# A change to a kernel

A Trainium2 kernel in raw Bass. Each change is traced through the code before it is run; then its result is given, and at the end why.

## The inputs

From the reference program:

~~~python
D_MODEL = 1024
BATCH = 1
SEQ = 512
DEPTH = 1
HEAD_DIM = 64
A_HEADS = 8
A_Q_RANK = 256
A_V_LATENT = 128
IDX_HEADS = 8
IDX_DIM = 64
B_HEADS = 8
D_FF = 2816
MAX_TOPK = 256
Q_BLOCK = 128
ROPE_THETA = 10000.0
EPS = 1e-6
A_WIDTH = A_HEADS * HEAD_DIM
B_WIDTH = B_HEADS * HEAD_DIM
IN_SPLITS = (A_Q_RANK, HEAD_DIM, A_V_LATENT, IDX_DIM, IDX_HEADS,
             B_WIDTH, B_WIDTH, B_WIDTH, D_MODEL, D_MODEL)
IN_COLS = sum(IN_SPLITS)
RET_HEADS = 8
RET_DK = 64
RET_DV = 128
DN_HEADS = 8
DN_DK = 128
DN_DV = 128
CHUNK = 128
SHORT_CONV = 4
FFN_CONV = 3
ROPE_BASE = 10000.0
GN_EPS = 1e-5
RET_QK = RET_HEADS * RET_DK
RET_V = RET_HEADS * RET_DV
DN_QK = DN_HEADS * DN_DK
DN_V = DN_HEADS * DN_DV
SPLITS = (RET_QK, RET_QK, RET_V, RET_V, DN_QK, DN_QK, DN_V, DN_V, DN_HEADS, DN_HEADS, D_MODEL, D_MODEL)
D_IN = sum(SPLITS)
DN_CONV_CH = 2 * DN_QK + DN_V
_drawn_inputs = setup_inputs
def setup_inputs(seed=0):
    out = dict(first_inputs(seed))
    for name, value in second_inputs(seed + 1).items():
        if name != "x":
            out[name + "_2"] = value
    return out
def setup_inputs(seed=0):
    import zlib
    import numpy as np
    out = dict(_drawn_inputs(seed))
    spreads = {}
    factors = {'g_ffn1': 3.939,
     'g_mix': 3.41,
     'g_cq': 6.108,
     'g_q_a': 8.0,
     'g_k_a': 8.0,
     'g_ffn2': 5.961,
     'ret_norm_g_2': 31.368,
     'dn_norm_g_2': 34.552,
     'ffn_conv_b_2': 64.0,
     'g_mix_2': 4.381,
     'g_ffn_2': 8.0}
    for name, (base, spread) in spreads.items():
        noise = np.random.default_rng([zlib.crc32(name.encode()), seed]).standard_normal(out[name].shape)
        drawn = base * np.exp(spread * noise) if base else spread * noise
        out[name] = __import__('jax').numpy.asarray(drawn.astype(out[name].dtype))
    for name, factor in factors.items():
        out[name] = (out[name] * factor).astype(out[name].dtype)
    return out
~~~

## The kernel

This version passes the check below. Parts that the changes do not touch are left out, as marked.

~~~python
import functools
import itertools
import math
import numpy as np
import concourse.bass as bass
from concourse import mybir
F32 = mybir.dt.float32
F32R = mybir.dt.float32r
I32 = mybir.dt.int32
ALU = mybir.AluOpType
ACT = mybir.ActivationFunctionType
AX = mybir.AxisListType
# ... lines 13 to 27 left out
NAMES = ['x', 'positions', 'g_ffn1', 'w1_gate', 'w1_up', 'w1_down', 'g_mix', 'w_in', 'g_cq', 'w_uq_a', 'w_q_idx',
# ... lines 29 to 32 left out
def two_blocks_kernel(nc, A, out):
# ... lines 34 to 44 left out
    raw = at("raw", [P, 2, 2048])
    wh = at("wh", [P, 2, 2048], F32R)
# ... lines 47 to 77 left out
    w_in = [sem("w_in0"), sem("w_in1")]
    w_hi = sem("w_hi")
    w_lo = sem("w_lo")
    w_used = sem("w_used")
# ... lines 82 to 84 left out
    EH = slice(1024, 2048)
# ... lines 86 to 99 left out
    def load(sp, u, slot, pieces):
        if not isinstance(u, int) or u >= 2:
            sp.wait_ge(w_lo, u - 1)
        for dst, src in pieces:
            sp.dma_start(dst, src).then_inc(w_in[slot], 16)
    def panel(sp, u, w, k0, nk, c0):
        dst = raw[:, u % 2, 0:nk * 512].rearrange("p (k c) -> p k c", k=nk)
# ... lines 107 to 109 left out
    def panel_parts(w, s, k0, c0):
        dst = raw[:, s, :].rearrange("p (k c) -> p k c", k=4)
        src = w[k0 * P:(k0 + 4) * P, c0:c0 + 512].rearrange("(k p) c -> p k c", p=P)
        return [(dst[:, k:k + 1], src[:, k:k + 1]) for k in range(4)]
    def up_parts(wg, wu, s):
        dst = raw[:, s, :].rearrange("p (k c) -> p k c", k=4)
# ... lines 116 to 125 left out
    def early_act(act, stage):
        for s in range(2):
            act.wait_ge(e_in[s], 32 * (EARLY.index(stage) + 1))
            act.activation(wh[:, s, EH], raw[:, s, EH], ACT.Copy).then_inc(e_hi, 1)
    def early_pool(pool, stage):
        for s in range(2):
            pool.wait_ge(e_hi, 2 * EARLY.index(stage) + s + 1)
            pool.tensor_tensor(wl[:, s, EH], raw[:, s, EH], wh[:, s, EH].bitcast(F32), ALU.subtract).then_inc(e_lo, 1)
    def await_early(pe, stage):
        pe.wait_ge(e_lo, 2 * EARLY.index(stage) + 2)
    def round_unit(act, u, slot, half_u, size=2048):
        act.wait_ge(w_in[slot], 32 * (half_u + 1))
        if not isinstance(u, int) or u >= 2:
            act.wait_ge(w_used, u - 1)
        nc.scalar.activation(wh[:, slot, 0:size], raw[:, slot, 0:size], ACT.Copy).then_inc(w_hi, 1)
    def rounds(act, u, n, size=2048):
        for j in range(u, u + n):
            round_unit(act, j, j % 2, j // 2, size)
    def lo_unit(pool, u, slot, size=2048):
        pool.wait_ge(w_hi, u + 1)
        for c in range(0, size, 1024):
            part = slice(c, c + 1024)
            ins = nc.gpsimd.tensor_tensor(wl[:, slot, part], raw[:, slot, part], wh[:, slot, part].bitcast(F32), ALU.subtract)
# ... lines 149 to 156 left out
    def unit_T(pe, u, slot, bank, k0, nk, mh, ml, first, last, ready=None, asides={}):
        pe.wait_ge(w_lo, u + 1)
        W, L = (x[:, slot, 0:nk * 512].rearrange("p (k c) -> p k c", k=nk) for x in (wh, wl))
# ... lines 160 to 167 left out
        ins.then_inc(w_used, 1)
        return ins
    def unit_N(pe, u, bank, k0, nk, sh, sl, first, last, ready=None, free=None, asides={}):
        pe.wait_ge(w_lo, u + 1)
        W, L = (x[:, u % 2, 0:nk * 512].rearrange("p (k c) -> p k c", k=nk) for x in (wh, wl))
# ... lines 173 to 185 left out
        ins.then_inc(w_used, 1)
# ... lines 187 to 201 left out
    def start_act_queue(act):
# ... lines 203 to 211 left out
        act.dma_start(wi_raw[:, :, :], A['w_in'][0, :, 512:520].rearrange("(k p) c -> p k c", p=P)).then_inc(late_in, 16)
# ... lines 213 to 294 left out
    def norm_act(act, n, g, u, cols):
        sq, rstd = nscr[n][:, 0:2, :], nscr[n][:, 3, :]
        size = 1024 if n else 2048
        rounds(act, u, 1, size)
        for k in range(KD):
            act.wait_ge(x_ready, KD * n + k + 1)
            act.activation(h_hi[:, k, :], xT[:, k, :], ACT.Copy, scale=gain(g, k)).then_inc(hi_ready, 1)
            if k == 3:
                rounds(act, u + 1, 1, size)
# ... lines 304 to 307 left out
        rounds(act, u + 2, 1)
# ... lines 309 to 313 left out
    def scaled_high(act, n, k, u):
        act.wait_ge(hf_ready, HF_DONE[n] + k + 1)
        act.wait_ge(w_used, u + 3 + k // 4)
# ... lines 317 to 357 left out
    def up_sp(sp, f, wg, wu):
        u0 = U[f"up{f}"]
        def step(i, s):
            dst = raw[:, s, :].rearrange("p (k c) -> p k c", k=4)
# ... lines 362 to 366 left out
        if f == 0:
            step(0, 0)
            start_sp(sp)
            step(0, 1)
# ... lines 371 to 373 left out
        with sp.Fori(1, STEPS) as i:
            for s in range(2):
                step(i, s)
# ... lines 377 to 381 left out
    def up_pe(pe, f):
        u0, b0, n = U[f"up{f}"], STEPS * f, 2 * f
        def step(i, bank, fresh=None, asides={}):
# ... lines 385 to 388 left out
        step(0, 0, (h_ready, H_DONE[n]), {7: lambda: norm_pe(pe, n, False)})
        pe.wait_ge(sd_ready, n + 1)
        step(1, 4)
        out = up_set if f < 2 else up_ev
        pe.wait_ge(out, b0 + 1)
        step(2, 0)
        with pe.Fori(1, STEPS // 2) as pair:
            for i, bank in ((2 * pair + 1, 4), (2 * pair + 2, 0)):
                pe.wait_ge(out, b0 + i - 1)
                step(i, bank)
    def up_act(act, f, aside=None):
# ... lines 400 to 420 left out
        rounds(act, u0 + 3, 1)
        evac(0, 0)
        rounds(act, u0 + 4, 1)
# ... lines 424 to 436 left out
    def up_dve(dve, f, aside=None):
        u0, b0, n = U[f"up{f}"], STEPS * f, 2 * f
        rstd = nscr[n][:, 3, :]
        def step(j, bank, par):
            dve.wait_ge(w_used, u0 + 2 * j + 2)
# ... lines 442 to 462 left out
        step(0, 0, 0)
        if aside:
            aside(dve)
        with dve.Fori(0, STEPS // 2) as pair:
            i = 2 * pair + 1
            step(i, 4, 1)
            step(i + 1, 0, 0)
# ... lines 470 to 488 left out
    def down_sp(sp, stage, w, steps, following=None):
        u0 = U[stage]
        def step(i):
            for s in range(2):
                pieces = [(raw[:, s, c:c + 512], w[bass.ds((2 * i + s) * P, P), c:c + 512]) for c in (0, 512)]
                load(sp, u0 + 2 * i + s, s, pieces)
        step(0)
        if following:
            sp.wait_ge(w_hi, u0 + 1)
            early_sp(sp, following)
        with sp.Fori(1, steps) as i:
            step(i)
    def half_of(i):
        return slice(1024 * (i % 2), 1024 * (i % 2) + 1024)
    def last_down_sp(sp, w):
        u0 = U["dn2"]
        def step(i, odd):
            for s in range(2):
                u = u0 + 2 * i + s
                sp.wait_ge(w_lo, u - 3 if odd or not isinstance(i, int) else u - 1)
                for c in (0, 512):
                    c1 = 1024 * odd + c
                    sp.dma_start(raw[:, s, c1:c1 + 512], w[bass.ds((2 * i + s) * P, P), c:c + 512]).then_inc(
                        (e_in if odd else w_in)[s], 16)
        step(0, 0)
        sp.wait_ge(w_hi, u0 + 1)
        with sp.Fori(0, STEPS // 2) as pair:
            step(2 * pair + 1, 1)
            step(2 * pair + 2, 0)
    def last_down_act(act, before):
        u0 = U["dn2"]
        def rnd(pair, odd):
            for s in range(2):
                u = u0 + 2 * (2 * pair + 2 - odd) + s
                act.wait_ge((e_in if odd else w_in)[s], 32 * (len(EARLY) + pair + 1 if odd else u0 // 2 + pair + 2))
                act.wait_ge(w_used, u - 3)
                act.activation(wh[:, s, half_of(odd)], raw[:, s, half_of(odd)], ACT.Copy).then_inc(w_hi, 1)
# ... lines 526 to 531 left out
    def last_down_pool(pool):
        u0 = U["dn2"]
        def low(u, s, odd):
            pool.wait_ge(w_hi, u + 1)
            pool.tensor_tensor(wl[:, s, half_of(odd)], raw[:, s, half_of(odd)], wh[:, s, half_of(odd)].bitcast(F32),
# ... lines 537 to 543 left out
    def down_act(act, stage, steps, before=None):
# ... lines 545 to 572 left out
    def down_pe(pe, stage, order, steps, mh, ml, ready, banks, free):
        u0 = U[stage]
        def step(i, first=False, last=False):
# ... lines 576 to 579 left out
            for s, n in itertools.product(range(2), range(KD)):
# ... lines 581 to 585 left out
                ins = mm3(PS[:, m, :], wh[:, s, m * P:(m + 1) * P], wl[:, s, m * P:(m + 1) * P],
# ... lines 587 to 589 left out
                if n == KD - 1:
                    ins.then_inc(w_used, 1)
                elif last and s == 1:
                    ins.then_inc(dn_done, 1)
        step(0, first=True)
        with pe.Fori(1, steps - 1) as i:
            step(i)
        step(steps - 1, last=True)
    def residual(dve, stage, order, steps, scale, m):
        if m < KD - 1:
            dve.wait_ge(dn_done, (KD - 1) * order + m + 1)
        else:
            dve.wait_ge(w_used, U[stage] + 2 * steps)
# ... lines 603 to 653 left out
    fl_mm, fl_ev = sem("fl_mm"), sem("fl_ev")
# ... lines 655 to 663 left out
        a = r1[:, 0:n].rearrange("p (t h d) -> p t h d", t=NT, h=heads)
        b = r2[:, 0:n].rearrange("p (t h d) -> p t h d", t=NT, h=heads)
        x1, x2 = src[:, :, :, 0:32], src[:, :, :, 32:64]
        v = nc.vector
        v.tensor_tensor(a, x1, c, ALU.mult)
        link(v.tensor_tensor(b, x2, s, ALU.mult))
        link(v.tensor_tensor(dst[:, :, :, 0:32], a, b, ALU.subtract))
        v.tensor_tensor(a, x1, s, ALU.mult)
        link(v.tensor_tensor(b, x2, c, ALU.mult))
        return v.tensor_tensor(dst[:, :, :, 32:64], a, b, ALU.add)
    um = U["merge1"]
    GATES, JOBS = 2 * KD, 4 * KD
    AHEAD, STICK, LATE = 4, ((4, 8, 2, 4), (2, 8, 2, 4), (2, 8, 2, 4), (2, 8, 2, 4)), 2
    SPARSE = 4 * [2, 1, 2, 1, 2] + [2, 1, 2, 1, 2, 1, 1, 2, 1, 1, 1, 1] + [4, 4, 8, 4, 12]
    STEPS1 = [8 + AHEAD + sum(sum(s) for s in STICK) + LATE] + SPARSE
    SPARE = {2: 6, 10: 5, 12: 5, 14: 5}
    at_mm = {"n": 0}
    def products(j):
        return 8 if j < GATES else 4
    def unit_of(j):
        return um + (j // 2 if j < GATES else GATES // 2 + (j - GATES) // 4)
    def ends_unit(j):
        return j + 1 == JOBS or unit_of(j + 1) != unit_of(j)
    def bank_of(j):
        if j < GATES:
            return SPARE.get(j, 7)
        return (0, 1, 7)[(j - GATES) % 3] if j < GATES + KD else 2 + (j - GATES - KD) % 5
    def job_done(j):
        if ends_unit(j):
            return w_used, unit_of(j) + 1
        return fl_mm, sum(not ends_unit(i) for i in range(j + 1))
    def ended(step):
        a, b = sum(STEPS1[:step]), sum(STEPS1[:step + 1])
        ends = list(itertools.accumulate(products(j) for j in range(JOBS)))
        return [j for j in range(JOBS) if a < ends[j] <= b]
    def fill(pe, n):
        for _ in range(n):
            at_mm["n"] += 1
            ends = list(itertools.accumulate(products(j) for j in range(JOBS)))
            j = next(j for j in range(JOBS) if ends[j] >= at_mm["n"])
            k = at_mm["n"] - 1 - (ends[j] - products(j))
            u = unit_of(j)
            if k == 0:
                if j == 0 or ends_unit(j - 1):
                    pe.wait_ge(w_lo, u + 1)
                before = [i for i in range(min(j, GATES)) if bank_of(i) == bank_of(j)]
                if j < GATES and before:
                    pe.wait_ge(fl_ev, before[-1] + 1)
                if j == GATES:
                    pe.wait_ge(b_lo, 4)
                    pe.wait_ge(a_lg, 8 * NT)
                if j == GATES + 2:
                    pe.wait_ge(fl_ev, GATES)
                if GATES + 3 <= j < GATES + KD:
                    pe.wait_ge(g_mul, j - GATES - 2)
                if j == GATES + KD:
                    pe.wait_ge(a_ylo, 8)
                if j >= GATES + KD + 5:
                    pe.wait_ge(g_mul, j - GATES - 4)
            if j < GATES:
                c, cols, mh, ml = j % 2, HALF, h_hi, h_lo
            else:
                c, cols, (mh, ml) = j % 4, 512, ((yb_hi, yb_lo) if j < GATES + KD else (ya_hi, ya_lo))
            at_k = slice(k * cols + c * P, k * cols + (c + 1) * P)
            ins = mm3(PS[:, bank_of(j), :], wh[:, u % 2, at_k], wl[:, u % 2, at_k], mh[:, k, :], ml[:, k, :],
                      k == 0, k == products(j) - 1)
            if k == products(j) - 1:
                if ends_unit(j):
                    ins.then_inc(w_used, 1)
                else:
                    ins.then_inc(fl_mm, 1)
    def gate_copy(eng, copy, j):
        eng.wait_ge(*job_done(j))
        if j >= 2:
            eng.wait_ge(fl_out[j % 2], 16 * (j // 2))
        copy((stage_b if j < 10 else stage_a)[:, j % 2, :], PS[:, bank_of(j), :]).then_inc(fl_ev, 1)
    def act_copy(dst, src):
        return nc.scalar.activation(dst, src, ACT.Copy)
    def gate_out(act, step):
        for j in ended(step):
# ... lines 744 to 761 stand in the diff
            u = um + v
            if v < GATES // 2:
                dst = raw[:, u % 2, :].rearrange("p (k c) -> p k c", k=KD)
                c0 = (3080 if v < 4 else 2056) + HALF * (v % 4)
                src = w[:, c0:c0 + HALF].rearrange("(k p) c -> p k c", p=P)
                load(sp, u, u % 2, [(dst[:, 0:4], src[:, 0:4]), (dst[:, 4:KD], src[:, 4:KD])])
            else:
                panel(sp, u, A['w_o_b' if v < 10 else 'w_o_a'][0], 0, 4, 512 * (v % 2))
            if 2 <= v < 3 + GATES // 2:
                for j in range(max(2 * v - 5, 0), min(2 * v - 3, GATES)):
                    sp.wait_ge(fl_ev, j + 1)
                    sp.dma_start(gates[j], (stage_b if j < 10 else stage_a)[:, j % 2, :]).then_inc(fl_out[j % 2], 16)
            if v == 7:
                for par in range(2):
                    sp.wait_ge(fl_out[par], 8 * KD)
                sp.wait_ge(b_pv, 4)
                for n in range(2):
                    sp.dma_start(sig_b[:, 4 * n:4 * n + 4, :], gates[4 * n:4 * n + 4].rearrange("k p t -> p k t")).then_inc(g_in, 16)
        for par in range(2):
            sp.wait_ge(fl_out[par], 8 * GATES)
        sp.wait_ge(a_lg, 8 * NT)
        for n in range(2):
            sp.dma_start(sig_a[:, 4 * n:4 * n + 4, :],
                         gates[KD + 4 * n:KD + 4 * n + 4].rearrange("k p t -> p k t")).then_inc(g_in, 16)
    def mid1_sp(sp):
        w = A['w_in'][0]
        for u, c0 in ((u1, 0), (u1 + 2, 520), (u1 + 6, 1032), (u1 + 8, 1544)):
            if u == u1 + 6:
                panel(sp, u1 + 4, A['w_uq_a'][0], 0, 2, 0)
                panel(sp, u1 + 5, A['w_q_idx'][0], 0, 2, 0)
                parts = panel_parts(w, 0, 0, c0)
                for dst, src in parts[2:4]:
                    sp.dma_start(dst, src).then_inc(k_in, 16)
                load(sp, u, 0, parts[0:2])
                panel(sp, u + 1, w, 4, 4, c0)
                continue
            if u == u1:
                for s in range(2):
                    load(sp, u + s, s, panel_parts(w, s, 4 * s, c0)[0:2])
                continue
            panel(sp, u, w, 0, 4, c0)
            panel(sp, u + 1, w, 4, 4, c0)
    def mid1_pool(pool):
        pool.wait_ge(x_ready, KD * 2)
        pool.memset(negone[:, :], -1.0)
        pool_link(pool.memset(lower[:, :], 0.0))
        pool.affine_select(out=negtri[:, :], in_=negone[:, :], compare_op=ALU.is_ge, fill=0.0, base=0,
                           pattern=[[-1, P]], channel_multiplier=1)
        pool.affine_select(out=lower[:, :], in_=lower[:, :], compare_op=ALU.is_ge, fill=NEG, base=0,
                           pattern=[[-1, P]], channel_multiplier=1).then_inc(m1_consts, 1)
        pool.wait_ge(late_in, 32)
        fold_gain(pool, wi_g, fold_i, wi_raw, 8, G_MIX).then_inc(wi_set, 1)
        los(pool, u1 + 2, 2)
        los(pool, u1 + 4, 2, 1024)
        pool.wait_ge(k_hi, 1)
        pool.tensor_tensor(wl[:, 0, EH], raw[:, 0, EH], wh[:, 0, EH].bitcast(F32), ALU.subtract).then_inc(k_lo, 1)
        los(pool, u1 + 6, 1, 1024)
        los(pool, u1 + 7, 3)
        pool.wait_ge(*by_act("qb3"))
        pool.wait_ge(h_ready, H_DONE[1] + KD + 1)
        pool.tensor_tensor(qbT[:, :, :], qbT[:, :, :], nscr[1][:, 3, :].unsqueeze(1).to_broadcast([P, 4, T]), ALU.mult).then_inc(qb_set, 1)
        los(pool, um, 1)
        for i in range(1, NT):
            pool.wait_ge(a_rused, 8 * i)
            d = score[:, soff[i] + i * P:soff[i + 1]]
            pool.affine_select(out=d, in_=d, compare_op=ALU.is_ge, fill=NEG, base=0,
                               pattern=[[-1, P]], channel_multiplier=1).then_inc(a_causal, 1)
        los(pool, um + 1, 1)
        for p in range(4):
            for h in (2 * p, 2 * p + 1):
                pool.wait_ge(b_sp, h + 1)
                earlier_keys(pool, h).then_inc(b_spm, 1)
            for h in (2 * p, 2 * p + 1):
                pool.wait_ge(b_exp, h + 1)
                earlier_keys(pool, h).then_inc(b_am, 1)
            los(pool, um + 2 + p, 1)
        los(pool, um + 6, 6)
    def earlier_keys(pool, h):
        for j in range(NT):
            d = stick[:, h % 3, off[j]:off[j] + P]
# ... lines 842 to 938 left out
    def index_act(act):
        n = 0
        act.wait_ge(w_used, u1 + 10)
        for i in range(1, NT):
            for h in range(8):
# ... lines 944 to 952 left out
                if n == 21:
                    gate_copy(act, act_copy, 0)
                n += 1
    def index_dve(dve):
        n = 0
        for i in range(1, NT):
            s = score[:, soff[i]:soff[i + 1]]
            for h in range(8):
                dve.wait_ge(a_relu, n + 1)
                w = widx[:, i, h:h + 1]
                if h == 0:
                    ins = dve.tensor_scalar(s, lgi[:, n % 2, 0:(i + 1) * P], w, None, ALU.mult)
                else:
                    dve.wait_ge(a_rused, n)
                    ins = dve.scalar_tensor_tensor(s, lgi[:, n % 2, 0:(i + 1) * P], w, s, ALU.mult, ALU.add)
                ins.then_inc(a_rused, 1)
                n += 1
    def topk_round(dve, n):
        i = 1 + n // (TOPK // 8)
        s = score[:, soff[i]:soff[i + 1]]
        if n % (TOPK // 8) == 0:
            dve.wait_ge(a_causal, i)
        dve_link(dve.max(rstat[:, 40:48], s))
        dve_link(dve.match_replace(s, rstat[:, 40:48], s, TAKEN))
        if (n + 1) % (TOPK // 8) == 0:
            dve_link(dve.tensor_scalar(drop[:, soff[i]:soff[i + 1]], s, -1e38, NEG, ALU.is_ge, ALU.mult))
    def scores_of(h):
        b = 3 * (h % 2)
        return PS[:, b:b + 3, :].rearrange("p a c -> p (a c)")[:, 0:SPAN]
    def pair_scores(pe, p, left, right, done):
        for j in range(NT):
            for h in (2 * p, 2 * p + 1):
                r = PER * (h % 2)
                ins = nc.tensor.matmul(scores_of(h)[:, off[j]:off[j] + wid[j]], left[r:r + PER, p, j * P:(j + 1) * P],
                                       right[r:r + PER, p, j * P:T], start=j < NT - 1, stop=False, skip_group_check=True)
        ins.then_inc(done, 1)
    def stick_pe(pe):
        fill(pe, AHEAD)
        pe.wait_ge(a_relu, 8 * (NT - 1))
        pe.wait_ge(*by_act("vb"))
        pe.wait_ge(qb_set, 1)
        for p in range(4):
            if p:
                pe.wait_ge(b_exp, 2 * p)
            pair_scores(pe, p, kbT, qbT, b_z)
            fill(pe, STICK[p][0])
            if p:
                stick_out(pe, p - 1)
            fill(pe, STICK[p][1])
            for h in (2 * p, 2 * p + 1):
                z = scores_of(h)
                pe.wait_ge(b_spm, h + 1)
                for j in range(NT):
                    for i in range(j, NT):
                        c = off[j] + (i - j) * P
                        ins = nc.tensor.matmul(z[:, c:c + wid[i]], negtri[:, :] if i == j else negone[:, :],
                                               stick[:, h % 3, off[i]:off[i] + wid[i]], start=False, stop=i == NT - 1,
                                               skip_group_check=True)
                ins.then_inc(b_acc, 1)
                fill(pe, STICK[p][2 + h % 2])
        fill(pe, LATE)
        stick_out(pe, 3)
    def stick_out(pe, p):
        pe.wait_ge(b_am, 2 * p + 2)
        if p == 0:
            pe.wait_ge(fl_ev, 3)
        if p:
            pe.wait_ge(b_lo, p)
        for j in range(NT):
            for h in (2 * p, 2 * p + 1):
                r = PER * (h % 2)
                ins = nc.tensor.matmul(PS[r:r + PER, 6, j * P:T], vb[:, j, h * PER:(h + 1) * PER],
                                       stick[:, h % 3, off[j]:off[j] + wid[j]], start=j == 0, stop=j == NT - 1,
                                       skip_group_check=True)
        ins.then_inc(b_pv, 1)
    def stick_act(act):
        rounds(act, um + 1, 1)
        for p in range(4):
            act.wait_ge(b_z, p + 1)
            for h in (2 * p, 2 * p + 1):
                e = stick[:, h % 3, :]
                if p and h % 2:
                    stick_hi(act, p - 1)
# ... lines 1036 to 1046 stand in the diff
        rounds(act, um + 6, 1)
    def stick_hi(act, p):
        act.wait_ge(b_pv, p + 1)
        act.activation(yb_hi[:, p, :], PS[:, 6, :], ACT.Copy).then_inc(b_hi, 1)
    def stick_dve(dve):
        share = 3 * (TOPK // 8) // 4
        late = 3
        def softplus(h):
            e = stick[:, h % 3, :]
            dve.wait_ge(b_ln, h + 1)
            dve.scalar_tensor_tensor(e, scores_of(h), 0.0, e, ALU.max, ALU.add).then_inc(b_sp, 1)
        def low(p):
            dve.wait_ge(b_hi, p + 1)
            dve.tensor_tensor(yb_lo[:, p, :], PS[:, 6, :], yb_hi[:, p, :].bitcast(F32), ALU.subtract).then_inc(b_lo, 1)
        for p in range(4):
            gate_copy(dve, dve.tensor_copy, 2 * p + 1)
            softplus(2 * p)
            for n in range(late):
                topk_round(dve, p * share + n)
            softplus(2 * p + 1)
            if p:
                low(p - 1)
            for n in range(late, share):
                topk_round(dve, p * share + n)
        low(3)
    LAG, GS = 2, 8 * NT
    def sparse_pe(pe):
        pe.wait_ge(b_exp, 8)
        for g in range(GS + LAG + 3):
            if g < GS:
                if g % 2 == 0:
                    i, S = g // 8, (g // 8 + 1) * P
                    if g:
                        pe.wait_ge(a_lg, g)
                    for h in (g % 8, g % 8 + 1):
                        r = PER * (h % 2)
                        nc.tensor.matmul(PS[:, h % 2, 0:S], qaT[r:r + PER, h // 2, i * P:(i + 1) * P],
                                         kaT[r:r + PER, 0:S], start=True, stop=True).then_inc(a_lgm, 1)
            fill(pe, SPARSE[g])
            n = g - LAG
            if n >= 4 and n % 4 == 0:
                quad = n // 4 - 1
                tiles_seen = quad // 2 + 1
                pe.wait_ge(a_pTev, quad + 1)
                pe.wait_ge(a_ylo, quad) if quad else pe.wait_ge(b_lo, 4)
                for pair in range(2):
                    for j in range(tiles_seen):
                        for h in (2 * pair, 2 * pair + 1):
                            r, v = PER * (h % 2), (4 * (quad % 2) + h) * PER
                            ins = nc.tensor.matmul(PS[r:r + 64, 6, pair * P:(pair + 1) * P], pn[:, j, v:v + PER],
                                                   pT[:, j, h * P:(h + 1) * P], start=j == 0, stop=j == tiles_seen - 1,
                                                   skip_group_check=True)
                ins.then_inc(a_o, 1)
            if 0 <= n < GS:
                i, h = n // 8, n % 8
                pe.wait_ge(a_pr, n + 1)
                if n == 8 * (NT - 1):
                    pe.wait_ge(fl_ev, 15)
                for j in range(i + 1):
                    ins = pe.transpose(PS[:, 2 + j, (h % 4) * P:(h % 4 + 1) * P], pr[:, n % 3, j * P:(j + 1) * P], ident[:, :])
                ins.then_inc(a_pT, 1)
    def quad_of_y(y, quad):
        i, pair = quad // 2, 2 * (quad % 2)
        return y[:, pair:pair + 2, i * P:(i + 1) * P]
    def sparse_act(act):
        for g in range(GS + LAG + 3):
            if g < GS:
                S = (g // 8 + 1) * P
                act.wait_ge(a_lg, g + 1)
                if g >= 3:
                    act.wait_ge(a_pT, g - 2)
                act.activation(pr[:, g % 3, 0:S], lg[:, g % 2, 0:S], ACT.Exp, bias=rstat[:, 32 + g % 2:33 + g % 2],
                               accum_out=rstat[:, 48 + g % 3:49 + g % 3]).then_inc(a_exp, 1)
            if 1 <= g <= GS:
                m = g - 1
                S = (m // 8 + 1) * P
                act.wait_ge(a_rec, g)
                act.activation(pr[:, m % 3, 0:S], pr[:, m % 3, 0:S], ACT.Copy, scale=rstat[:, 38 + m % 2:39 + m % 2]).then_inc(a_pr, 1)
            n = g - LAG
            if 0 <= n < GS and n % 4 == 3:
# ... lines 1127 to 1172 left out
    def mid1_act(act):
# ... lines 1174 to 1177 left out
        rounds(act, u1 + 3, 1)
        act.wait_ge(w_used, u1 + 2)
# ... lines 1180 to 1185 left out
        rounds(act, u1 + 4, 1, 1024)
# ... lines 1187 to 1194 left out
        act.wait_ge(w_used, u1 + 4)
# ... lines 1196 to 1200 left out
        rounds(act, u1 + 5, 1, 1024)
        act.wait_ge(k_in, 32)
        act.activation(wh[:, 0, EH], raw[:, 0, EH], ACT.Copy).then_inc(k_hi, 1)
        for k in (4, 5):
            scaled_high(act, 1, k, u1)
        rounds(act, u1 + 6, 1, 1024)
        act.wait_ge(w_used, u1 + 5)
# ... lines 1208 to 1211 left out
        rounds(act, u1 + 7, 1)
        act.wait_ge(m1_sd, 3)
        act.activation(stat[:, 8:40], stat[:, 8:40], ACT.Sqrt).then_inc(m1_sd, 1)
        rounds(act, u1 + 8, 1)
# ... lines 1216 to 1220 left out
        act.wait_ge(w_used, u1 + 8)
        act.activation(kbT[:, :, :], PS[:, 4:8, :], ACT.Copy).then_inc(m1_act, 1)
        rounds(act, u1 + 9, 1)
        act.wait_ge(qi_T, 1)
        act.activation(qiT[:, :, :], PS[:, 4:8, :], ACT.Copy).then_inc(m1_act, 1)
        rounds(act, um, 1)
        act.wait_ge(qa_T, 1)
        act.activation(qaT[:, :, :], PS[:, 4:8, :], ACT.Copy, scale=PER ** -0.5).then_inc(m1_act, 1)
    def mid1_dve(dve):
# ... lines 1230 to 1263 left out
        dve.wait_ge(w_used, u1 + 6)
# ... lines 1265 to 1278 left out
    def gate_sigmoid(act, n, sig):
        act.wait_ge(g_in, 32 * (n // 2 + 1))
        part = sig[:, 4 * (n % 2):4 * (n % 2) + 4, :]
        act.activation(part, part, ACT.Sigmoid).then_inc(g_sig, 1)
    def branch_b(dve, m):
        j = GATES + m
# ... lines 1285 to 1289 left out
    def merge1_act(act):
        rounds(act, um + 10, 1)
        gate_sigmoid(act, 2, sig_a)
        gate_sigmoid(act, 3, sig_a)
        rounds(act, um + 11, 1)
        for m in range(KD):
            act.wait_ge(g_sum, m + 1)
            act.activation(mg_hi[:, m, :], sig_a[:, m, :], ACT.Copy).then_inc(g_hi, 1)
            if m in (4, 6):
                rounds(act, um + 10 + m // 2, 1, 1024)
    def merge1_dve(dve):
        for m in range(4, KD):
            branch_b(dve, m)
        for m in range(KD + 1):
            if m < KD:
                j = GATES + KD + m
# ... lines 1306 to 1345 left out
    MM1 = sum(not ends_unit(j) for j in range(JOBS))
# ... lines 1347 to 1350 left out
    def wide_load(sp, o):
        u = wide_unit(o)
        c0 = (2048, 7184, 8208)[o // 4] + HALF * (o % 4)
        dst = raw[:, u % 2, :].rearrange("p (k c) -> p k c", k=KD)
        src = A['w_in_2'][0][:, c0:c0 + HALF].rearrange("(k p) c -> p k c", p=P)
        load(sp, u, u % 2, [(dst[:, 0:4], src[:, 0:4]), (dst[:, 4:KD], src[:, 4:KD])])
    def wide_mm(pe, q, bank, k0, k1):
# ... lines 1358 to 1361 left out
        for k in range(k0, k1):
            s = slice(k * HALF + c * P, k * HALF + (c + 1) * P)
            ins = mm3(PS[:, bank, :], wh[:, u % 2, s], wl[:, u % 2, s], h_hi[:, k, :], h_lo[:, k, :], k == 0, k == KD - 1)
        if k1 == KD:
            if c:
                ins.then_inc(w_used, 1)
            else:
                ins.then_inc(fl_mm, 1)
    def wide_done(q):
        return (w_used, wide_unit(q // 2) + 1) if q % 2 else (fl_mm, MM1 + q // 2 + 1)
    def wide_out(act, q, bank):
# ... lines 1373 to 1376 left out
        act.activation(stage2[s % 2][:, :], PS[:, bank, :], ACT.Copy).then_inc(fl_ev, 1)
    def wide_store(sp, o):
        for s in (2 * o - KD, 2 * o - KD + 1):
            sp.wait_ge(fl_ev, GATES + s + 1)
# ... lines 1381 to 1506 left out
    def ret_act(act):
# ... lines 1508 to 1511 left out
        rounds(act, u2 + 3, 1)
        rounds(act, u2 + 4, 1)
# ... lines 1514 to 1518 left out
        rounds(act, u2 + 5, 1)
        for k in range(4, KD):
            scaled_high(act, 3, k, u2)
        rounds(act, u2 + 6, 1)
# ... lines 1523 to 1525 left out
        rounds(act, u2 + 7, 2)
        act.wait_ge(w_used, u2 + 6)
        act.activation(rv[:, :, 0:512], PS[:, 0:4, :], ACT.Copy).then_inc(rv_ev, 1)
        act.wait_ge(w_used, u2 + 8)
        act.activation(rv[:, :, 512:1024], PS[:, 4:8, :], ACT.Copy).then_inc(rv_ev, 1)
        rounds(act, u2 + 9, 1)
# ... lines 1532 to 1542 left out
        for p in range(4):
# ... lines 1544 to 1549 left out
            rounds(act, u2 + 10 + p, 1)
# ... lines 1551 to 1571 left out
    def ret_dve(dve):
# ... lines 1573 to 1578 left out
        dve.wait_ge(w_used, u2 + 2)
# ... lines 1580 to 1582 left out
        dve.wait_ge(w_used, u2 + 4)
# ... lines 1584 to 1597 left out
        for p in range(4):
            even, odd = 2 * p, 2 * p + 1
            dve.wait_ge(r_sc, p + 1)
            for h in (even, odd):
# ... lines 1602 to 1605 left out
                for j in range(NT):
                    c = slice(off[j], off[j] + wid[j])
# ... lines 1608 to 1672 left out
    def first_merge(pe, u, k0, k1):
# ... lines 1674 to 1676 left out
        for k in range(k0, k1):
            for m, bank in enumerate(MERGE_BANKS[n]):
# ... lines 1679 to 1683 left out
                ins = mm3(PS[:, bank, :], wh[:, u % 2, c0:c0 + P], wl[:, u % 2, c0:c0 + P], yr_hi[:, lead + k, :],
                          yr_lo[:, lead + k, :], lead + k == 0, lead + k == KD - 1)
        if k1 == 4:
            ins.then_inc(w_used, 1)
# ... lines 1688 to 1691 left out
    def merge2a_act(act):
        rounds(act, ua + 2, 1)
        act.wait_ge(w_used, ua + 2)
        for m, bank in ((1, 5), (2, 6), (3, 7), (0, 2)):
            act.activation(M1[:, m, :], PS[:, bank, :], ACT.Copy).then_inc(M1_copied, 1)
        rounds(act, ua + 3, 3)
        act.wait_ge(w_used, ua + 4)
# ... lines 1699 to 1712 left out
    def branch_part(pe, u, bank, k0, k1, ms=range(4)):
        if k0 % 4 == 0:
            pe.wait_ge(w_lo, u + 1)
        for k in range(k0, k1):
            for m in ms:
                c0 = (k % 4) * 512 + m * P
                ins = mm3(PS[:, bank + m, :], wh[:, u % 2, c0:c0 + P], wl[:, u % 2, c0:c0 + P], do_hi[:, k, :], do_lo[:, k, :],
                          k == 0, k == KD - 1)
        if k1 % 4 == 0:
            ins.then_inc(w_used, 1)
    def merge2b_load(act):
        for par in range(2):
            act.wait_ge(fl_out[par], 8 * GATES + 8 * GATES)
# ... lines 1726 to 1729 left out
    def merge2b_act(act):
        rounds(act, ub + 3, 1)
        act.wait_ge(g_in, IN1 + 32)
        for n in range(2):
            part = sig_r[:, 4 * n:4 * n + 4, :]
            act.activation(part, part, ACT.Sigmoid).then_inc(g_sig, 1)
        rounds(act, ub + 4, 1, 1024)
        act.wait_ge(gd_in, 32)
        for n in range(2):
            part = sig_d[:, 4 * n:4 * n + 4, :]
            act.activation(part, part, ACT.Sigmoid).then_inc(g_sig, 1)
        for m in range(KD):
            act.wait_ge(g_sum, KD + m + 1)
            act.activation(mh2[:, m, :], sig_d[:, m, :], ACT.Copy).then_inc(g_hi, 1)
            if m in (3, 5):
                rounds(act, ub + 2 + m - m // 5, 1, 1024)
    def merge2b_dve(dve):
        dve.wait_ge(M1_copied, 5)
        for n in range(2):
            dve.wait_ge(g_sig, SIG1 + n + 1)
            part = M1[:, 4 * n:4 * n + 4, :]
            dve.tensor_tensor(part, part, sig_r[:, 4 * n:4 * n + 4, :], ALU.mult).then_inc(g_mul, 1)
        for n in range(2):
            dve.wait_ge(g_sig, SIG1 + 3 + n)
            dve.wait_ge(w_used, ub + 2 + 2 * n)
# ... lines 1755 to 1822 left out
    def delta_sp(sp):
        w = A['w_in_2'][0]
        for pp in range(4):
            for j, cols in enumerate(((3072, 4096), (5120, 6144))):
                for s in range(2):
                    dst = raw[:, (ud + s) % 2, :].rearrange("p (k c) -> p k c", k=4)
# ... lines 1829 to 1842 left out
    def delta_pe(pe):
        mm = nc.tensor.matmul
        for pp in range(4):
# ... lines 1846 to 1894 left out
            pe.wait_ge(fl_ev, GATES + q - KD + 1)
            wide_mm(pe, q + 2, 2, 0, KD)
            turn_v(pe, pp, 6)
            pe.wait_ge(fl_ev, GATES + q - KD + 2)
            wide_mm(pe, q + 3, 3, 0, KD)
            await_point(pe, "dve", pp, "T0")
            for l, b in enumerate(LEVELS):
# ... lines 1902 to 1919 left out
                for e in range(2):
                    pe.wait_ge(d_Xm, n + e + 1)
                    t_bank, u_bank = tu_banks(l, e)
                    for c in range(NT):
                        part = slice(c * 32, (c + 1) * 32)
                        for r in (0, 64):
                            o = side(e, r)
                            mm(PS[r:r + 64, t_bank, part], block_of(Uc, e, c, o), halves(block_of_X(e, c, o), b)[0],
                               start=True, stop=True)
                        for o in (0, 64):
                            ins = mm(PS[o:o + 64, u_bank, part], block_of_X(e, c, o), halves(block_of(Uc, e, c, o), b)[1],
# ... lines 1931 to 1992 left out
    def panel_b(pe, u, k0, k1):
        if k0 == 4:
            pe.wait_ge(w_lo, u + 1)
        for k in range(k0, k1):
            for m in range(4):
                c0 = (k % 4) * 512 + m * P
                ins = mm3(PS[:, 4 + m, :], wh[:, u % 2, c0:c0 + P], wl[:, u % 2, c0:c0 + P], h_hi[:, k, :], h_lo[:, k, :],
                          k == 0, k == KD - 1)
        if k1 == KD:
            ins.then_inc(w_used, 1)
    panel_at = [0, 0, 0, 0]
    def next_panel(pe, pp, n):
        mh, ml = (h_hi, h_lo) if pp < 3 else (do_hi, do_lo)
        for _ in range(n):
# ... lines 2007 to 2014 left out
            if s < 2:
                pe.wait_ge(fl_ev, GATES + 4 * pp + 3 + s)
# ... lines 2017 to 2021 left out
            ins = mm3(PS[:, m, :], wh[:, u % 2, c0:c0 + P], wl[:, u % 2, c0:c0 + P], mh[:, k, :], ml[:, k, :], k == 0, k == KD - 1)
            if s % 16 == 15:
                ins.then_inc(w_used, 1)
# ... lines 2025 to 2033 left out
    def delta_act(act):
        for pp in range(4):
            u = ud + 6 * pp
            q = 2 * (IN_RET + 2 * pp)
            if pp == 0:
                rounds(act, u + 2, 2)
# ... lines 2040 to 2043 left out
            rounds(act, u + 4, 1)
            act.wait_ge(w_used, u + 4)
# ... lines 2046 to 2052 left out
            rounds(act, u + 5, 1)
# ... lines 2054 to 2059 left out
            rounds(act, u + 6, 1)
            wide_out(act, q + 2, 2)
            wide_out(act, q + 3, 3)
            rounds(act, u + 7, 1)
# ... lines 2064 to 2074 left out
            rounds(act, u + 8, 1)
# ... lines 2076 to 2083 left out
            if pp < 3:
                rounds(act, u + 9, 1)
# ... lines 2086 to 2107 left out
        by = rk.rearrange("p (e c) -> p e c", e=2).unsqueeze(3).to_broadcast([P, 2, NT, P])
        at_point(nc.vector.tensor_tensor(chunks(wvb[:, :, :]), chunks(PS[:, bank:bank + 2, :]), by, ALU.mult), "dve")
    def delta_dve(dve):
        tt = nc.vector.tensor_tensor
        for pp in range(4):
            dve.wait_ge(w_used, ud + 6 * pp + 2)
# ... lines 2114 to 2147 left out
            def start_block(dst, src, mask, half):
                for e in range(2):
                    for r in (0, 64):
                        o = half(e, r)
# ... lines 2152 to 2165 left out
            for l, b in enumerate(LEVELS):
# ... lines 2167 to 2177 left out
                for e in range(2):
                    dve.wait_ge(d_TU, n + e + 1)
                    part = slice(e * 256, (e + 1) * 256)
                    first, second = halves(Tc[:, part], b)[0], halves(Uc[:, part], b)[1]
# ... lines 2182 to 2228 left out
    def last_down_pe(pe):
# ... lines 2230 to 2235 left out
        def products(i, s, t, c):
            a, b = (x[:, 2 * i + s, t * P:(t + 1) * P] for x in (act_hi, act_lo))
            at_c = 1024 * (i % 2) + c * 512
            w, l = (x[:, s, at_c:at_c + 512] for x in (wh, wl))
# ... lines 2240 to 2244 left out
        def step(i, ts=range(NT)):
            pe.wait_ge(a_ready, 2 * STEPS + i + 1)
            for s in range(2):
# ... lines 2248 to 2251 left out
                if ts[-1] != 3 or len(ts) == NT:
                    ins.then_inc(w_used, 1)
        pe.wait_ge(up_ev, 3 * STEPS - 1)
        turn_x((2, 3))
        step(0, (2, 3))
        pe.wait_ge(up_ev, 3 * STEPS)
        turn_x((0, 1))
        step(0, (0, 1))
        for i in range(1, STEPS - 1):
            step(i)
# ... lines 2262 to 2303 left out
    def final_sp(sp):
        o = out[0].rearrange("(t p) d -> p t d", p=P)
        sp.wait_ge(w_used, U["dn2"] + 2 * (STEPS - 2))
# ... lines 2307 to 2316 left out
    with nc.Block() as block:
        @block.sync
        def _(sp):
            up_sp(sp, 0, (A['w1_gate'][0], 0), (A['w1_up'][0], 0))
            down_sp(sp, "dn0", A['w1_down'][0], STEPS, [panel_parts(A['w_in'][0], s, 4 * s, 0) for s in range(2)])
# ... lines 2322 to 2441 left out
~~~

## The check

Each version is built for the chip and then run in the instruction-level simulator with its race detector on. The run must end, and the outputs must be finite and agree with the reference within bounds. A version can fail by a data race, a semaphore race, a deadlock, NaN or inf, wrong values, a read of memory that it has not written, or a refusal by the build. The simulator fills memory that was never written with NaN and refuses most reads of bytes that still belong to an earlier tile.

## Change 1, to the kernel above

~~~diff
--- before.py
+++ after.py
@@ -744,18 +744,7 @@
             if 10 <= j < GATES:
                 gate_copy(act, act_copy, j)
                 if ends_unit(j):
-                    half_round(act, unit_of(j) + 2, 0)
-        for j in ended(step - 1):
-            if 10 <= j < GATES and ends_unit(j):
-                half_round(act, unit_of(j) + 2, 1)
-    def half_round(act, u, half):
-        part = slice(1024 * half, 1024 * half + 1024)
-        if half == 0:
-            act.wait_ge(w_in[u % 2], 32 * (u // 2 + 1))
-            act.wait_ge(w_used, u - 1)
-        ins = act.activation(wh[:, u % 2, part], raw[:, u % 2, part], ACT.Copy)
-        if half:
-            ins.then_inc(w_hi, 1)
+                    rounds(act, unit_of(j) + 2, 1)
     def merge1_sp(sp):
         w = A['w_in'][0]
         for v in range(12):
@@ -1036,11 +1025,12 @@
                 act_link(act.activation(e, scores_of(h), ACT.Abs))
                 act_link(act.activation(e, e, ACT.Exp, scale=-1.0))
                 act.activation(e, e, ACT.Ln, bias=one_c).then_inc(b_ln, 1)
+            if p == 0:
+                act.wait_ge(fl_ev, 2)
+            gate_copy(act, act_copy, 2 * p + 2)
             for h in (2 * p, 2 * p + 1):
                 act.wait_ge(b_acc, h + 1)
                 act.activation(stick[:, h % 3, :], scores_of(h), ACT.Exp).then_inc(b_exp, 1)
-                if h % 2 == 0:
-                    gate_copy(act, act_copy, 2 * p + 2)
             rounds(act, um + 2 + p, 1)
         gate_copy(act, act_copy, 9)
         stick_hi(act, 3)
~~~

### Trace

1. The diff, hunk by hunk.
 - `gate_out`: the first `half_round` call becomes `rounds(act, unit_of(j) + 2, 1)`.
 - `gate_out`: the loop over `ended(step - 1)` that issued the second half goes, and so does `half_round`. Touched: `wh`/`raw` slots, `w_in`, `w_used`, `w_hi`.
 - `stick_act`: at p == 0 there is a new `act.wait_ge(fl_ev, 2)`.
 - `stick_act`: `gate_copy(act, act_copy, 2 * p + 2)` moves from after the even head's Exp to before both Exps and their `b_acc` waits. Touched: PSUM banks 6 and 7, `stage_b`, `fl_out`, `fl_ev`, and the time of `b_exp`.

2. Hunk 1, which units. Jobs 11, 13 and 15 end units um+5, um+6 and um+7, so the rounded units are um+7, um+8 and um+9. The old half 0 waited for `w_in[u % 2]` at `32 * (u // 2 + 1)` and `w_used` at u-1. `round_unit` waits for `w_in[slot]` at `32 * (half_u + 1)` with half_u = j // 2, and for `w_used` at u-1 since u is at least 2. These are the same waits at the same place in the queue, so ACT stalls on nothing new.
 One ACTIVATE over 0:2048 replaces two over 1024 columns, and `w_hi` rises once per unit as before, only earlier. Pool's `los(pool, um + 6, 6)` waits `w_hi` at u+1, and that increment now sits on the instruction that writes all 2048 columns.

3. Does the earlier write of the second half overwrite `wh` still in use? Slot u%2 was last read by unit u-2. Its end raises `w_used` to u-1, which is the wait kept. For um+7 that is um+6, raised by job 11, whose completion `gate_copy` has already awaited. `raw` is complete because both pieces of `load` raise `w_in` by 16. The second half has the same cover as the first.

4. Could the load behind `w_in` depend on a later ACT act?
 - SP v = 7 loads um+7 after `w_lo` um+6, which is `los` of um+5, rounded in `stick_act` at p = 3.
 - v = 8 loads um+8 after `w_lo` um+7, rounded by `rounds(act, um + 6, 1)`. Before it, v = 7 stores gates 9 and 10 (`fl_ev` 11), copied before job 11.
 - v = 9 loads um+9 after `w_lo` um+8, rounded at job 11. v = 8 stores gates 11 and 12, both copied before job 13's round.
 No cycle arises. The printed code shows no other use of `half_round`; unprinted lines are not judged.

5. Hunk 2, product counts. Starting `at_mm` from AHEAD = 4 would give only 22 products before PE waits `b_exp` 2, too few for job 2 at 24. But `STEPS1[0]` begins with an extra 8, and `index_act` copies job 0 before the stick phase, so 8 products were filled earlier in lines left out. The counts are then:
 - p = 0: 12 after AHEAD, 16 after `STICK[0][0]`, 24 after the next 8, then 26 and 30.
 - p = 1: 32, 40, 42, 46.
 - p = 2: 48, 56, 58, 62.
 - p = 3: 64, 72, 74, 78, and LATE brings 80.

6. Can ACT now block forever, since the copy precedes the `b_acc` waits? Job 2p+2 needs 24, 40, 56 and 72 products. Each is reached by `fill(pe, STICK[p][1])`, before PE's first `b_spm` wait of the same p. The remaining waits inside those fills must not need the Exps of this p.
 - p = 0: job 2 needs `w_lo` um+2, from `rounds(act, um + 1, 1)` at the head of `stick_act` and Pool's `los(pool, um + 1, 1)`. Its bank, 6, has no earlier job.
 - p = 1: job 4 needs `fl_ev` 4 (bank 7 last held job 3) and `w_lo` um+3. The latter is rounded at the end of p = 0. `stick_out(pe, 0)` before it needs `b_am` 2, which follows the Exps of p = 0.
 - p = 3: job 8 needs `fl_ev` 8, met by DVE's copy of job 7 at the head of its p = 3, and um+4 rounded at the end of p = 2. `stick_out(pe, 2)` needs `b_lo` 2, from `low(1)` in DVE's p = 2, whose `b_hi` 2 is raised by `stick_hi` before this p's copy.
 No fill needs what ACT holds back.

7. The `fl_out` waits of the moved copies.
 - Copy 2 waits `fl_out[0]` at 16: gate 0, stored at v = 2 after `w_lo` um+1.
 - Copy 4 waits 32: gate 2, stored at v = 3 after `w_lo` um+2.
 - Copy 6 waits 48: gate 4, at v = 4 after `w_lo` um+3, rounded at the end of p = 0.
 - Copy 8 waits 64: gate 6, at v = 5 after `w_lo` um+4, rounded at the end of p = 1.
 All precede the p that needs them, so `stage_b` slots are also free when rewritten.

8. `fl_ev` is raised by two engines, so can a count be met by the wrong copy? Formerly copy 2 followed `b_acc` 1, hence `b_spm` 1, `b_sp` 1 and DVE's `softplus(0)`, which DVE issues after copy 1. That chain is gone. Without it, copy 2 could raise `fl_ev` to 2 before copy 1. The added `act.wait_ge(fl_ev, 2)` comes before copy 2, when only copies 0 and 1 can have counted. The replacement order holds.

9. Does that new wait end? DVE's first instruction group in `stick_dve` is copy 1, waiting for `w_used` um+1 at product 16. PE reaches 16 right after the p = 0 scores. Job 1 waits only `fl_ev` 1, from copy 0. It ends.

10. Order for p ≥ 1, where no wait was added. Job 4 in bank 7 waits for `fl_ev` 4, so copies 0 to 3 are complete before job 4 exists, and copy 4 comes after. Job 6 waits 6 and job 8 waits 8 likewise; jobs 5, 7 and 9 wait 5, 7 and 9. Copy 3 against copy 2: job 3 ends at product 32, after PE's `b_exp` 2 wait, which follows copy 2 on ACT. Each SP wait for j+1 therefore identifies gate j.

11. PSUM banks. Copy 2 reads bank 6 while PE may be in job 3 on bank 7; `stick_out` at p = 0 waits `fl_ev` 3 before touching bank 6. Copies 4, 6 and 8 read bank 7, and the next job there waits for that copy. DVE's `softplus` reads banks 0 to 5. The Trainium skill on PSUM makes any two engines in one bank and quadrant an error, and no such pair is open here.

12. Weighing. The riskiest new access is ACT's early copy of job 2, whose count could come before that of copy 1; `act.wait_ge(fl_ev, 2)` closes it. The single-piece round keeps its waits, and the arithmetic is unchanged. The version is forecast to pass, the residue lying in unprinted lines.

Verdict before the run: it passes the check (chance of passing: 92 in 100).

### Result

The version passed the check. It also gave the right result on a Trainium2 chip.

## Why change 1 passed

A near version failed with a semaphore race:

~~~text
SemaphoreRace: Activation (I-1948) increments semaphore 191:fl_ev from 2 to 3 and is not ordered after SP (I-295)'s wait for it >= 2, which can be met by DVE (I-3644) (incremented it to 2) and also by this update: on hardware the wait may pass after either.
~~~

From that version to this one:

~~~diff
--- before.py
+++ after.py
@@ -1026,4 +1026,6 @@
                 act_link(act.activation(e, e, ACT.Exp, scale=-1.0))
                 act.activation(e, e, ACT.Ln, bias=one_c).then_inc(b_ln, 1)
+            if p == 0:
+                act.wait_ge(fl_ev, 2)
             gate_copy(act, act_copy, 2 * p + 2)
             for h in (2 * p, 2 * p + 1):
~~~

The weak place is the moved copy of job 2. ACT's `gate_copy(act, act_copy, 2 * p + 2)` and DVE's `gate_copy(dve, dve.tensor_copy, 2 * p + 1)` both raise `fl_ev`.

In the kernel before the change, copy 2 stood after `act.wait_ge(b_acc, h + 1)`. That wait follows `b_spm`, `b_sp` and `softplus(0)`, which DVE issues after copy 1. Before the `b_acc` waits nothing puts copy 2 behind copy 1: job 2 is in bank 6, and PE reaches its 24th product without copy 1.

The deciding rule, in the message and in the code's counts, is that an increment which a wait did not count must be ordered after that wait or after the increments that it counted. In the near version, which lacks the two lines, SP's wait for 2 (in code, `sp.wait_ge(fl_ev, j + 1)` for gate 1) can be met by DVE's increment or by ACT's. The message names engines and ids; that the two are copy 1 and copy 2 is likely. SP could then store gate 1 before it is staged (not run).

With `act.wait_ge(fl_ev, 2)`, only copies 0 and 1 can have counted when copy 2 begins. For p of 1 and more, PE's bank-7 waits on `fl_ev` 4, 6 and 8 order jobs 4, 6 and 8 behind the earlier copies.

The trace in hindsight. The forecast was right. Step 8 decided it: it found the lost `b_acc` to `softplus(0)` chain and closed it with the added wait. The near version's message names SP's wait for 2, which step 10 covers only in its general line on SP.

The counts hold on recount: job 2 ends at 24, and the p = 0 fills reach 12, 16, 24, 26 and 30. Step 5's eight earlier products rest on left-out lines, supported by the extra 8 in `STEPS1`. Step 4 left unprinted lines unjudged. The pass settles the deadlock doubts of steps 4, 6 and 9 for this build.

To carry over. When a copy that raises a semaphore shared by two engines moves ahead of a wait, check whether that wait indirectly ordered it behind the other engine's increment, and whether a new wait restores that order for every threshold whose wait it does not already follow.
